# A change to a kernel

A Trainium2 kernel in raw Bass. Each change is traced through the code before it is run; then its result is given, and at the end why.

## The inputs

From the reference program:

~~~python
D_MODEL = 1024
BATCH = 1
SEQ = 256
DEPTH = 2
N_A_LAYERS = DEPTH // 2
N_B_LAYERS = DEPTH - N_A_LAYERS
D_FF = 2816
CHUNK = 128
GMLP_HALF = 2 * D_MODEL
GMLP_GROUPS = 16
GMLP_GROUP_DIM = GMLP_HALF // GMLP_GROUPS
N_HEADS = 8
QK_NOPE = 128
QK_ROPE = 64
V_DIM = 128
KV_RANK = 256
Q_RANK = 512
Q_BLOCK = 128
ROPE_THETA = 10000.0
RMS_EPS = 1e-6
LN_EPS = 1e-5
NEG_INF = -1e30
DEPTH_2 = 1
RET_HEADS = 4
RET_DK = 64
RET_DV = 128
RET_QK = RET_HEADS * RET_DK
RET_V = RET_HEADS * RET_DV
FOX_HEADS = 8
FOX_DH = 64
FOX_W = FOX_HEADS * FOX_DH
D_FF_2 = -(-8 * D_MODEL // (3 * 256)) * 256
ROPE_BASE = 10000.0
EPS = 1e-6
IN_SIZES = (RET_QK, RET_QK, RET_V, RET_V, FOX_W, FOX_W, FOX_W, FOX_HEADS, D_MODEL, D_MODEL)
IN_COLS = sum(IN_SIZES)
_drawn_inputs = setup_inputs
def setup_inputs(seed=0):
    out = dict(first_inputs(seed))
    for name, value in second_inputs(seed + 1).items():
        if name != "x":
            out[name + "_2"] = value
    return out
def setup_inputs(seed=0):
    import zlib
    import numpy as np
    out = dict(_drawn_inputs(seed))
    spreads = {}
    factors = {'ffn_post_g': 3.545,
     'mix_pre_g': 2.775,
     'gmlp_ln_g': 6.568,
     'gmlp_ln_b': 6.641,
     'gmlp_b_s': 4.179,
     'kv_norm_g': 4.416,
     'kv_a_norm_g': 4.601,
     'mla_q_norm_g': 8.0,
     'g_mix_2': 6.411,
     'g_ret_norm_2': 8.0,
     'g_fox_q_2': 8.0,
     'g_fox_k_2': 8.0,
     'g_ffn_2': 7.154}
    for name, (base, spread) in spreads.items():
        noise = np.random.default_rng([zlib.crc32(name.encode()), seed]).standard_normal(out[name].shape)
        drawn = base * np.exp(spread * noise) if base else spread * noise
        out[name] = __import__('jax').numpy.asarray(drawn.astype(out[name].dtype))
    for name, factor in factors.items():
        out[name] = (out[name] * factor).astype(out[name].dtype)
    return out
~~~

## The kernel

This version passes the check below. Parts that the changes do not touch are left out, as marked.

~~~python
from contextlib import ExitStack
import math
import numpy as np
import concourse.bass as bass
from concourse import mybir
ALU = mybir.AluOpType
ACT = mybir.ActivationFunctionType
AX_X = mybir.AxisListType.X
F32 = mybir.dt.float32
F32R = mybir.dt.float32r
I32 = mybir.dt.int32
P = 128
BANK = 512
SLOTS = 6
# ... lines 15 to 36 left out
    half = rope // 2
# ... lines 38 to 47 left out
def build(nc, a, out):
    S, D = a["x"].shape[1:]
    TT = S // P
# ... lines 51 to 58 left out
    R_Q = a["mla_q_norm_g"].shape[1]
    ROPE = a["w_dkv"].shape[1] - R_KV
    H = 8
# ... lines 62 to 73 left out
    with ctx:
# ... lines 75 to 77 left out
        def sem(name):
            if name not in sems:
                sems[name] = ctx.enter_context(nc.semaphore(name))
            return sems[name]
# ... lines 82 to 95 left out
        half_neg = sb("half_neg", [P, 40])
# ... lines 97 to 101 left out
        ps = ctx.enter_context(nc.psum_tensor("ps", [P, 8, BANK], F32))
# ... lines 103 to 123 left out
        qlat = view(5248, TT, R_Q)
        qnt = view(6272, H, S)
# ... lines 126 to 128 left out
        p_sb = view(10880, 3, 3 * P)
        pt_sb = view(12032, 2, 3 * P)
# ... lines 131 to 174 left out
        def st(name, n=1):
            if name not in cols:
                cols[name] = (at[0], n)
                at[0] += n
                assert at[0] <= 400
            c, n = cols[name]
            return stat[:, c:c + n]
# ... lines 182 to 221 left out
        slot_used = [sem(f"slot_used{i}") for i in range(SLOTS)]
        W_OUT = [0, 1, 2, 3, 4, 5] + [2, 3, 4, 5, 0, 1] + [2, 3, 4, 5]
        DKV = [0, 1, 2, 3]
        UKV = [4, 5, 2, 3]
        DQ = [0, 1, 2, 3]
        UQ = [4, 5, 0, 1, 2, 3, 4, 5]
        WO = [0, 1, 4, 5, 2, 3, 4, 5]
        RET_O = [4, 5, 0, 1]
        FOX_O = [4, 5, 2, 3]
        OUT2 = [0, 1, 4, 5, 2, 3, 4, 5]
        MIX2 = [Z_GT, Z_QR, Z_QF, Z_KF, Z_VR, Z_VF, Z_AR, Z_AR + BANK, Z_AF, Z_AF + BANK]
# ... lines 233 to 239 stand in the diff
            use = [0] * SLOTS
            def take(s):
                use[s] += 1
                return use[s] - 1
            def load(s, n, first, second):
                if not (isinstance(n, int) and n == 0):
                    sp.wait_ge(lo_done[s], n)
                for dst, src in (first, second):
# ... lines 248 to 263 left out
            def ffn_rest(w_gate, w_up, w_down, between=(), following=None):
# ... lines 265 to 270 left out
                parts = len(between) + 1
                for part in range(parts):
# ... lines 273 to 277 left out
                    if part < len(between):
                        between[part]()
# ... lines 280 to 283 left out
                for f in range(2):
                    for half in range(2):
                        cut = slice(half * BANK, (half + 1) * BANK)
# ... lines 287 to 289 left out
            def ffn(w_gate, w_up, w_down, between=(), following=None):
                ffn_first(w_gate, w_up)
                ffn_rest(w_gate, w_up, w_down, between, following)
            def tile512(s, n, w, col):
                load(s, n, (pair(s)[:, 0, :], w[:, 2 * s, bass.ds(col, BANK)]),
                     (pair(s)[:, 1, :], w[:, 2 * s + 1, bass.ds(col, BANK)]))
            def wide(w, col0, tiles):
                base = list(use)
                with sp.Fori(0, tiles) as i:
                    for s in range(4):
                        tile512(s, i + base[s], w, i * BANK + col0)
# ... lines 301 to 343 left out
            wide(w_in, HALF + BANK, 1)
# ... lines 345 to 372 left out
            for i, s in enumerate(UQ):
                w = uq[:, i % 4, (i // 4) * 768:(i // 4 + 1) * 768]
                load(s, take(s), (raw[:, s, 0:384], w[:, 0:384]), (raw[:, s, 384:768], w[:, 384:768]))
            all_rows(WO, chunked(a["mla_w_o"][0]))
# ... lines 377 to 415 left out
            for t in range(TT):
                for half in range(2):
                    sp.wait_ge(sem("h_new"), 29 + 2 * t + half)
                    cut = slice(half * BANK, (half + 1) * BANK)
# ... lines 420 to 422 left out
        def _(pool):
# ... lines 424 to 428 left out
            step(nc.gpsimd.memset(half_neg[:], -0.5))
# ... lines 430 to 444 left out
        def _(act):
            use = [0] * SLOTS
            seen = {}
# ... lines 448 to 451 left out
            def high(s, n, gain=None, width=None, each=None):
                act.wait_ge(raw_in[s], n * 32 + 32)
                if not (isinstance(n, int) and n == 0):
                    act.wait_ge(slot_used[s], n)
# ... lines 456 to 464 left out
            def take(s):
                use[s] += 1
                return use[s] - 1
            def highs(slots, gain=None, width=None):
                for s in slots:
                    high(s, take(s), gain, width)
# ... lines 471 to 475 left out
            def tile0():
                act.wait_ge(sem("tile0_done"), count("tile0_done"))
            def ffn_first(name, pre):
# ... lines 479 to 485 left out
                act.wait_ge(slot_used[3], use[3])
                gated_tile(1, pre)
                more(3)
            def ffn_rest(name, pre, then=None):
                base, b = [n - 1 for n in use], seen.get("hid_full", 0)
                def turned_hidden(j):
                    act.wait_ge(sem("hid_full"), j + (b + 1))
                    nc.scalar.copy(hthi[:].rearrange("p c n -> p (c n)"), ps[:, 6, :]).then_inc(sem("ht_high"), 1)
                def turned_tile(t):
# ... lines 495 to 499 left out
                    for f in range(2 * t):
                        act.wait_ge(*latest(4 + f))
                        nc.scalar.copy(hthi[:, f, cut], ps[:, 6 + f, 0:P]).then_inc(sem("ht_high"), 1)
                turned_hidden(0)
                with act.Fori(1, NF - 1) as j:
                    for s in range(3):
                        high(s, j + base[s], name)
                    act.wait_ge(slot_used[3], j + base[3])
# ... lines 508 to 517 left out
                for f in range(2):
                    act.wait_ge(sem(f"end_in{f}"), 32 * n)
                    nc.scalar.copy(xhi[:, f, :], xraw[:, f, :]).then_inc(sem("x_high"), 1)
# ... lines 521 to 523 left out
                last = slot_used[3], use[3]
# ... lines 525 to 535 left out
            def latest(s):
                return slot_used[s], use[s]
            def squares(src, name, t, part):
                if sum_before[name]:
                    act.wait_ge(sem("sum_ready"), sum_before[name])
                nc.scalar.activation(sq_out[:, 0:src.shape[-1]] if part is None
                                     else sq_out[:, part * BANK:(part + 1) * BANK], src, ACT.Square,
# ... lines 543 to 547 left out
            def h_squares(name, t):
                count("h_new", 2)
                act.wait_ge(sem("h_new"), seen["h_new"])
                squares(h[:, t, :], f"{name}{t}", t, None)
            def flip_high(t, bank, at=0):
                act.wait_ge(sem("flip_full"), count("flip_full"))
                nc.scalar.copy(kthi[:, at:at + 4, t * P:(t + 1) * P], ps[:, bank, :].rearrange("p (c n) -> p c n", c=4)
                               ).then_inc(sem("flip_high"), 1)
            def after_ffn(post, pre, rest):
                acc_squares(post, 0, 0)
                tile0()
# ... lines 559 to 562 left out
                flip_high(0, 6)
                flip_high(0, 7, 4)
# ... lines 565 to 567 left out
                flip_high(1, 6)
                flip_high(1, 7, 4)
                h_squares(pre, 1)
            def after_rows(post, pre, done, then):
# ... lines 572 to 575 left out
                else:
                    acc_squares(post, 0, 0)
                    tile0()
# ... lines 579 to 581 left out
                flip_high(0, 6)
                if post:
                    acc_squares(post, 1, 0)
                flip_high(0, 7, 4)
# ... lines 586 to 589 left out
                nc.scalar.activation(st("table"), half_neg[:, 0:1], ACT.Silu)
                flip_high(1, 6)
                flip_high(1, 7, 4)
                h_squares(pre, 1)
            def wide(pairs, gain, root, func, dst, then, opening, between=None):
                base = list(use)
                def tile(i, par, more, first=False):
                    def evacuate(t):
                        return nc.scalar.activation(dst(t, i * 1024 + par * BANK), ps[:, 4 + 2 * par + t, :], func,
                                                    scale=st(f"r_{root}{t}"))
                    if first:
                        act.wait_ge(*rooted(root + "0"))
                        tile0()
# ... lines 603 to 607 left out
                    act.wait_ge(slot_used[3], i * 2 + (base[3] + par))
# ... lines 609 to 614 left out
                tile(0, 0, more(0, 0), opening)
                tile(0, 1, more(0, 1))
                if between:
                    between()
# ... lines 619 to 630 left out
            flip_high(0, 6)
            flip_high(0, 7, 4)
            act.wait_ge(sem("gcol_ready"), 1)
            highs([0, 1, 2, 3], "ffn00")
            act.wait_ge(sem("x_in1"), 16)
            squares(h[:, 1, :], "pre_ffn001", 1, None)
            flip_high(1, 6)
            flip_high(1, 7, 4)
            ffn_first("ffn00", "pre_ffn00")
            highs([4, 5])
# ... lines 641 to 646 left out
            def spatial_weights():
                for r in range(GROUPS // 4):
                    act.wait_ge(sem("wst_full"), r + 1)
                    nc.scalar.copy(wst[:, 4 * r:4 * r + 4, :].rearrange("p g t -> p (g t)"), ps[:, r, :]
                                   ).then_inc(sem("wst_ready"), 1)
            wide(4, "mix0", "pre_mix0", ACT.Gelu_apprx_tanh, lambda t, c: vu[:, t, bass.ds(c, BANK)], following(), True,
                 spatial_weights)
            highs([4, 5])
            for r in range(GROUPS // 2):
                act.wait_ge(sem("flip_full"), count("flip_full"))
                nc.scalar.copy(kthi[:, 2 * r:2 * r + 2, :].rearrange("p c n -> p (c n)"), ps[:, 6 + r % 2, :]
                               ).then_inc(sem("flip_high"), 1)
                if r >= 2 and r < 7:
                    highs(W_OUT[2 * r + 2:2 * r + 4])
# ... lines 661 to 663 left out
            highs([4, 5])
# ... lines 665 to 667 left out
            def ukv_high(i):
                high(UKV[i], take(UKV[i]), width=UNIT, each=gain_col["kva"] + i % 2)
# ... lines 670 to 674 left out
            tile0()
# ... lines 676 to 685 left out
            nc.scalar.copy(kthi[:, 8:10, :].rearrange("p c n -> p (c n)"), ps[:, 6, :]).then_inc(sem("flip_high"), 1)
            act.wait_ge(sem("krt_full"), 1)
            for e in range(2):
                own = slice(64 * e, 64 * e + 64)
                nc.scalar.copy(krt2[own, e, :], ps[own, 7, 0:S]).then_inc(sem("krt_ready"), 1)
# ... lines 691 to 697 left out
            for half in range(2):
                for b in range(2):
                    act.wait_ge(sem("knt_full"), 2 * half + b + 1)
                    nc.scalar.copy(knt[:, 4 * half + 2 * b:4 * half + 2 * b + 2, :].rearrange("p c n -> p (c n)"),
                                   ps[:, 4 + b, :]).then_inc(sem("knt_ready"), 1)
                if half == 0:
                    highs([4, 5])
# ... lines 705 to 707 left out
            after_ffn("post_ffn10", "pre_mix1", rest)
            def uq_high(i):
                high(UQ[i], take(UQ[i]), width=768, each=gain_col["q"] + i % 4)
            def q_out(t):
                act.wait_ge(*rooted(f"pre_mix1{t}"))
                nc.scalar.activation(qlat[:, t, :], ps[:, 4 + t, :], ACT.Copy,
                                     scale=st(f"r_pre_mix1{t}")).then_inc(sem("qlat_ready"), 1)
            def q_squares(t):
# ... lines 716 to 750 stand in the diff
                        for t in range(TT):
                            blk = probs[:, i % 3, 0:P] if t == 0 else probs[:, i % 3, P:3 * P]
# ... lines 753 to 758 stand in the diff
                                       ).then_inc(sem(kind + "_pt_ready"), 1)
                        if after:
                            after(i - 1)
            def outputs_high(i):
                act.wait_ge(sem("flip_full"), count("flip_full"))
                nc.scalar.copy(kthi[:, i:i + 2, :].rearrange("p c n -> p (c n)"), ps[:, 7, :]
# ... lines 765 to 779 stand in the diff
            ffn_first("ffn11", "pre_ffn11")
            highs([4, 5])
            rest = ffn_rest("ffn11", "pre_ffn11", following("mix2"))
            after_ffn("post_ffn11", "pre_mix2", rest)
            act.wait_ge(sem("f_gained"), 1)
            act.wait_ge(*latest(4))
            nc.scalar.copy(f_high_low[:, :, 0:8], raw[:, 4, 0:8 * KC].rearrange("p (c n) -> p c n", c=KC)
# ... lines 787 to 790 left out
            def mix2_out(n, t, func=ACT.Copy):
                return nc.scalar.activation(z[:, t, MIX2[n]:MIX2[n] + BANK], ps[:, MIX2_BANK[n] + t, :], func,
# ... lines 793 to 800 left out
            tile0()
# ... lines 802 to 808 left out
            for n in range(1, 4):
                for s in range(3):
                    more(s)
                if n == 3:
                    act.wait_ge(sem("logf_x"), 1)
                    nc.scalar.activation(logf[:, 1, :], logf[:, 1, :], ACT.Exp, scale=-1.0).then_inc(sem("logf_e"), 1)
# ... lines 815 to 817 left out
                for t in range(TT):
                    ins = mix2_out(n, t)
                    if n >= 2:
                        ins = nc.scalar.activation(fg[:, t, (n - 2) * BANK:(n - 1) * BANK], ps[:, MIX2_BANK[n] + t, :],
# ... lines 822 to 830 left out
            for r in range(2):
                act.wait_ge(sem("rqk_full"), r + 1)
                nc.scalar.copy(rqk_t[:, 2 * r:2 * r + 2, :].rearrange("p c n -> p (c n)"), ps[:, r, :]
# ... lines 834 to 851 left out
            nc.scalar.activation(st("table"), half_neg[:, 0:1], ACT.Exp)
            highs(RET_O[0:2])
            mix2_half(6, 0)
            fox_turned(1, 0, qpad)
            def fox_exp(i):
                act.wait_ge(sem("fox_max_ready"), i + 1)
                for t in range(TT):
                    blk = p2_sb[:, i % 3, 0:P] if t == 0 else p2_sb[:, i % 3, P:3 * P]
                    k = t * H + i
                    ins = nc.scalar.activation(blk, blk, ACT.Exp, bias=st(f"fox_nmax{i}", TT)[:, t:t + 1],
                                               accum_out=st("fox_sums", TT * H)[:, k:k + 1])
                ins.then_inc(sem("fox_exp_done"), 1)
            def fox_probs(i):
                act.wait_ge(sem("fox_pt_full"), i + 1)
                nc.scalar.copy(pt2_sb[:, i % 2, :], ps[:, 6, 0:3 * P]).then_inc(sem("fox_pt_ready"), 1)
            def flip_high_pair(c, bank):
                act.wait_ge(sem("flip_full"), count("flip_full"))
                nc.scalar.copy(kthi[:, c:c + 2, :].rearrange("p c n -> p (c n)"), ps[:, bank, :]
                               ).then_inc(sem("flip_high"), 1)
# ... lines 871 to 873 left out
            for i in range(H):
                if i >= 2:
                    fox_probs(i - 2)
                if i % 2 == 0:
# ... lines 878 to 885 left out
                    else:
                        highs(RET_O[2:3])
                        fox_exp(i)
                        highs(RET_O[3:4])
                        highs(FOX_O[2:3])
                        mix2_half(n, 1)
                        highs(FOX_O[3:4])
                else:
                    fox_exp(i)
                    if i == 1:
                        flip_high(0, 2, 8)
                        flip_high(1, 3, 8)
# ... lines 898 to 900 left out
            highs(FOX_O[0:1])
# ... lines 902 to 906 left out
            highs(FOX_O[1:2])
            sigmoid(Z_AF, 0)
            flip_high_pair(14, 6)
            highs(OUT2[0:2])
            sigmoid(Z_AF, 1)
            highs(OUT2[2:4])
            count("tile0_done")
            flip_high(0, 4)
            flip_high(0, 5, 4)
            flip_high(1, 6)
            flip_high(1, 7, 4)
            highs(OUT2[4:6])
            highs(OUT2[6:8])
            after_rows(None, "pre_ffn2", None, following("ffn2"))
            ffn_first("ffn2", "pre_ffn2")
            highs([4, 5])
            ffn_rest("ffn2", "pre_ffn2")
        @block.vector
        def _(dve):
            use = [0] * SLOTS
            seen = {}
            own = [0]
            def count(name, by=1):
                seen[name] = seen.get(name, 0) + by
                return seen[name]
# ... lines 932 to 938 left out
            def low(s, n, gain=None, width=None, each=None):
                dve.wait_ge(hi_done[s], n + 1)
                if gain is not None:
                    for c in range(2):
                        cut, k = slice(c * BANK, c * BANK + (width or BANK)), gain_col[gain] + 2 * s + c
                        ins = nc.vector.scalar_tensor_tensor(out=wlo[:, s, cut], in0=raw[:, s, cut], scalar=gcol[:, k:k + 1],
                                                             in1=f32(whi[:, s, cut]), op0=ALU.mult, op1=ALU.subtract)
                elif each is not None:
                    ins = nc.vector.scalar_tensor_tensor(out=wlo[:, s, 0:width], in0=raw[:, s, 0:width],
                                                         scalar=gcol[:, each:each + 1], in1=f32(whi[:, s, 0:width]),
                                                         op0=ALU.mult, op1=ALU.subtract)
                else:
                    w = slice(0, width or UNIT)
                    ins = nc.vector.tensor_tensor(wlo[:, s, w], raw[:, s, w], f32(whi[:, s, w]), ALU.subtract)
                ins.then_inc(lo_done[s], 1)
            def take(s):
                use[s] += 1
                return use[s] - 1
            def lows(slots, gain=None, width=None):
                for s in slots:
                    low(s, take(s), gain, width)
            def following(gain=None, width=None):
                return lambda s: low(s, take(s), gain, width)
# ... lines 962 to 1040 left out
            def tile0():
                dve.wait_ge(sem("tile0_done"), count("tile0_done"))
            def flip_low(t, bank, at=0):
                dve.wait_ge(sem("flip_high"), count("flip_high"))
                cut = slice(t * P, (t + 1) * P)
                nc.vector.tensor_tensor(ktlo[:, at:at + 4, cut], ps[:, bank, :].rearrange("p (c n) -> p c n", c=4),
                                        f32(kthi[:, at:at + 4, cut]), ALU.subtract).then_inc(sem("kt_ready"), 1)
            def flip_low_pair(c, bank):
                dve.wait_ge(sem("flip_high"), count("flip_high"))
                nc.vector.tensor_tensor(ktlo[:, c:c + 2, :].rearrange("p c n -> p (c n)"), ps[:, bank, :],
                                        f32(kthi[:, c:c + 2, :]).rearrange("p c n -> p (c n)"), ALU.subtract
                                        ).then_inc(sem("kt_ready"), 1)
# ... lines 1053 to 1066 left out
            def after_rows(post, k, done, then):
                def renewed(t):
                    if post:
                        renew(post, t)
                    else:
                        for half in range(2):
                            cut = slice(half * BANK, (half + 1) * BANK)
# ... lines 1074 to 1081 left out
                else:
                    tile0()
                renewed(0)
                then(2)
                flip_low(0, 6)
                then(3)
                flip_low(0, 7, 4)
# ... lines 1089 to 1094 left out
                flip_low(1, 6)
                flip_low(1, 7, 4)
# ... lines 1097 to 1150 left out
            flip_low(0, 6)
            flip_low(0, 7, 4)
            lows([0, 1, 2, 3], "ffn00")
            flip_low(1, 6)
            flip_low(1, 7, 4)
            ffn_first("ffn00", "pre_ffn00")
            lows([4, 5])
# ... lines 1158 to 1163 left out
            V_TILES = HALF // BANK
            for k in range(2 * V_TILES):
                if k + 1 < 2 * V_TILES:
                    lows([0, 1, 2, 3], "mix0")
                else:
                    lows([0, 1, 2, 3])
                if k < V_TILES:
                    dve.wait_ge(sem("wide_read"), 2 + k + 1)
                    for t in range(TT):
                        mark(nc.vector.bn_stats(st("bn", 48)[:, (4 * t + k) * 6:(4 * t + k) * 6 + 6],
                                                v_sb[:, t, k * BANK:(k + 1) * BANK]))
# ... lines 1175 to 1202 left out
            for r in range(GROUPS // 2):
# ... lines 1204 to 1206 left out
                if r == 0:
                    lows([4, 5])
                if r >= 2 and r < 7:
                    lows(W_OUT[2 * r + 2:2 * r + 4])
# ... lines 1211 to 1213 left out
            lows([4, 5])
# ... lines 1215 to 1219 left out
            def ukv_low(i):
                low(UKV[i], take(UKV[i]), width=UNIT, each=gain_col["kva"] + i % 2)
# ... lines 1222 to 1251 left out
            for half in range(2):
                dve.wait_ge(*v_done[half])
                nc.vector.tensor_copy(v_mla[:, :, half * 512:(half + 1) * 512], ps[:, 6:8, :]).then_inc(sem("v_read"), 1)
                if half == 0:
                    lows([4, 5])
            more(2)
            more(3)
            rest = ffn_rest("ffn10", "pre_kv", following("mix1"))
            after_ffn("post_ffn10", 3, rest)
            def uq_low(i):
                low(UQ[i], take(UQ[i]), width=768, each=gain_col["q"] + i % 4)
            uq_low(0)
# ... lines 1264 to 1271 stand in the diff
            def rotate_queries(half):
                dve.wait_ge(sem("qrope_full"), half + 1)
                for t in range(TT):
                    rotate(qrope[:, t, 4 * half:4 * half + 4, :],
                           ps[:, ROPE_BANK[half], t * 256:t * 256 + 256].rearrange("p (h r) -> p h r", h=4),
                           rcos[:, t, :], rsin[:, t, :], 4, rope_t)
                settle()
# ... lines 1279 to 1282 left out
            def mask_max(kind, i, bank, dst):
                mx = st(f"{kind}_mx{i % 2}", TT)
# ... lines 1285 to 1288 left out
                ins.then_inc(sem(kind + "_masked"), 1)
                dve.wait_ge(sem(kind + "_masked"), i + 1)
                return mx
            def softmax(kind, probs, after):
                def masked(i):
                    dve.wait_ge(sem(kind + "_scores_full"), i + 1)
                    if i >= 3:
                        dve.wait_ge(sem(kind + "_pt_full"), i - 2)
                    mx = mask_max(kind, i, 4 + i % 2, probs[:, i % 3, :])
                    nc.vector.tensor_tensor(st(f"{kind}_nmax{i}", TT), mx, st("q_nscale", TT), ALU.mult
                                            ).then_inc(sem(kind + "_max_ready"), 1)
                def normed(i):
                    dve.wait_ge(sem(kind + "_exp_done"), i + 1)
                    rcp = st(f"{kind}_rcp{i % 2}", TT)
                    mark(nc.vector.reciprocal(rcp, st(f"{kind}_sum{i % 2}", TT)))
                    settle()
                    nc.vector.tensor_scalar(probs[:, i % 3, 0:P], probs[:, i % 3, 0:P], rcp[:, 0:1], None, ALU.mult)
                    nc.vector.tensor_scalar(probs[:, i % 3, P:3 * P], probs[:, i % 3, P:3 * P], rcp[:, 1:2], None,
                                            ALU.mult).then_inc(sem(kind + "_p_ready"), 1)
                masked(0)
                for i in range(H):
                    if i + 1 < H:
                        masked(i + 1)
                    normed(i)
                    if i >= 1:
                        after(i - 1)
                after(H - 1)
# ... lines 1316 to 1324 stand in the diff
            dve.wait_ge(sem("mask_in"), 16)
            dve.wait_ge(*rooted("q0"))
            dve.wait_ge(*rooted("q1"))
            for t in range(TT):
                mark(nc.vector.tensor_scalar(st("q_scale", TT)[:, t:t + 1], st(f"r_q{t}"), MLA_SCALE, None, ALU.mult))
                mark(nc.vector.tensor_scalar(st("q_nscale", TT)[:, t:t + 1], st(f"r_q{t}"), -MLA_SCALE, None, ALU.mult))
            settle()
            softmax("mla", p_sb, between_heads)
            flip_low_pair(H - 2, 7)
            done = latest(WO[-1])
            after_rows("post_mix1", 4, done, following("ffn11"))
            ffn_first("ffn11", "pre_ffn11")
            lows([4, 5])
# ... lines 1338 to 1349 left out
            lows([0, 1, 2, 3], "mix2")
            lows([0, 1, 2, 3], "mix2")
# ... lines 1352 to 1358 left out
            lows([0, 1, 2, 3], "mix2")
# ... lines 1360 to 1378 left out
            lows([0, 1, 2], "mix2")
# ... lines 1380 to 1383 left out
            lows([3], "mix2")
# ... lines 1385 to 1414 left out
            lows([0, 1, 2, 3], "mix2")
# ... lines 1416 to 1428 left out
            lows([0, 1, 2, 3], "mix2")
# ... lines 1430 to 1449 left out
            lows(RET_O[0:2])
# ... lines 1451 to 1470 left out
            for i in range(H):
# ... lines 1472 to 1481 left out
                if i in (0, 2, 4):
                    lows([0, 1, 2, 3], "mix2")
                if i == 1:
                    flip_low(0, 2, 8)
                    flip_low(1, 3, 8)
                if i == 6:
                    lows(RET_O[2:4])
                    yr_done = latest(RET_O[3])
                    lows(FOX_O[2:4])
            fox_out(0)
            lows(FOX_O[0:1])
            flip_low_pair(12, 0)
            lows(FOX_O[1:2])
# ... lines 1495 to 1497 left out
            lows(OUT2[0:2])
# ... lines 1499 to 1503 left out
            for t in range(TT):
                zf = z[:, t, Z_AF:Z_AF + D]
                if t == 0:
                    tile0()
# ... lines 1508 to 1514 left out
                if t == 0:
                    lows(OUT2[2:4])
                    flip_low(0, 4)
                    flip_low(0, 5, 4)
            flip_low(1, 6)
            flip_low(1, 7, 4)
            lows(OUT2[4:6])
            lows(OUT2[6:8])
# ... lines 1523 to 1525 left out
            lows([4, 5])
            ffn_rest("ffn2", "pre_ffn2")
            for t, done in enumerate(((sem("tile0_done"), count("tile0_done")), (sem("down_done"), 5))):
                for half in range(2):
# ... lines 1530 to 1533 left out
                    cut = slice(half * BANK, (half + 1) * BANK)
# ... lines 1535 to 1537 left out
        def _(pe):
            use = [0] * SLOTS
            seen = {}
            def count(name, by=1):
                seen[name] = seen.get(name, 0) + by
                return seen[name]
# ... lines 1544 to 1554 left out
            def made(s, n):
                pe.wait_ge(lo_done[s], n + 1)
            def take(s):
                use[s] += 1
                return use[s] - 1
# ... lines 1560 to 1563 left out
            def flip(t, src, banks=(6, 7), ready=None):
                for b, bank in enumerate(banks):
                    if ready:
                        ready(b)
                    turn(bank, lambda c: src(4 * b + c, t)).then_inc(sem("flip_full"), 1)
                    count("kt_ready")
            def flip_h(k, t):
# ... lines 1571 to 1574 left out
                        pe.wait_ge(sem(f"x_in{t}"), 16)
                flip(t, lambda c, t: h[:, t, c * P:(c + 1) * P], ready=renewed)
            def tile_product(n_of, bank=4):
                for s in range(4):
                    made(s, n_of(s))
                    for c in range(2):
                        k = 2 * s + c
                        for t in range(TT):
# ... lines 1583 to 1589 stand in the diff
                        made(s, n_of(s))
                        if s % 2 == 0:
# ... lines 1592 to 1597 stand in the diff
                            ins = product(ps[:, 4 + t, 0:width], kt(kc, t), rhs, kc == 0, kc == KC - 1)
                        if t:
                            ins.then_inc(slot_used[s], 1)
                    if t == 0:
                        ins.then_inc(sem("tile0_done"), 1)
            def row_half(s, c, t, half, first, last):
                rhs = slot(s, lambda x: x[:, half * BANK:(half + 1) * BANK])
                return product(ps[:, 2 * t + half, :], kt(c, t), rhs, first, last)
            def row_chunk(s, c, t, first, last):
                for half in range(2):
                    ins = row_half(s, c, t, half, first, last)
                return ins
            def row_unit(slots, c, last):
                s = slots[c]
                made(s, take(s))
                for t in range(TT):
                    ins = row_chunk(s, c, t, c == 0, last)
                ins.then_inc(slot_used[s], 1)
            def end_rows(slots, chunks, k, turned=0):
                tail = range(chunks - 4, chunks)
                for t in range(TT):
                    for c in tail[:2]:
                        if t == 0:
                            made(slots[c], take(slots[c]))
                        ins = row_chunk(slots[c], c, t, c == 0, False)
                        if t:
                            ins.then_inc(slot_used[slots[c]], 1)
                    for half in range(2):
                        for c in tail[2:]:
                            if t == 0 and half == 0:
                                made(slots[c], take(slots[c]))
                                if turned:
                                    pe.wait_ge(sem("kt_ready"), turned)
# ... lines 1631 to 1633 left out
                            if t and half:
                                ins.then_inc(slot_used[slots[c]], 1)
# ... lines 1636 to 1643 left out
            def ffn_first(k):
                opening(k, lambda s: use[s])
                for s in range(4):
                    take(s)
            def ffn_rest(following=None):
                b, b_ht = seen.get("hid_ready", 0), seen.get("ht_low", 0)
# ... lines 1650 to 1655 left out
                def down_half(f, t, half, first=False):
                    rhs = slot(4 + f, lambda x: x[:, half * BANK:(half + 1) * BANK])
# ... lines 1658 to 1662 left out
                def down(j, first=False):
                    pe.wait_ge(sem("ht_low"), j + (b_ht + 1))
                    for f in range(2):
                        made(4 + f, j + base[4 + f])
                        for t in range(TT):
                            ins = down_chunk(f, t, first)
                        ins.then_inc(slot_used[4 + f], 1)
                def gate_up(j, t):
                    for s in range(4):
                        made(s, j + base[s])
                        for c in range(2):
                            k = 2 * s + c
                            ins = product(ps[:, 4 + t, :], kt(k, t), slot(s, lambda x: x[:, c * BANK:(c + 1) * BANK]),
                                          k == 0, k == KC - 1)
                        if t:
                            ins.then_inc(slot_used[s], 1)
# ... lines 1679 to 1690 left out
                def last_half(t, half):
                    cut = slice(half * BANK, (half + 1) * BANK)
# ... lines 1693 to 1699 left out
                for f in range(2):
                    made(4 + f, last - 1 + base[4 + f])
# ... lines 1702 to 1713 left out
                for f in range(2):
                    down_chunk(f, 1).then_inc(slot_used[4 + f], 1)
# ... lines 1716 to 1724 left out
            def wide(pairs, k=None, between=None):
                base, b = list(use), seen.get("wide_read", 0)
                def tile(i, par, first=False):
                    pe.wait_ge(sem("wide_read"), i * 2 + (b + par + 1))
                    if first:
                        opening(k, lambda s: base[s])
# ... lines 1731 to 1734 left out
                if between:
                    between()
# ... lines 1737 to 1766 left out
            def gmlp_out(r):
                pe.wait_ge(sem("kt_ready"), kt_base + r + 1)
                for c in (2 * r, 2 * r + 1):
                    s = W_OUT[c]
                    made(s, take(s))
                    for t in range(TT):
                        ins = row_chunk(s, c, t, c == 0, False)
                    ins.then_inc(slot_used[s], 1)
            spatial(0)
            spatial(1)
            kt_base = seen["kt_ready"]
            for r in range(GROUPS // 2):
                pe.wait_ge(sem("mixed"), r + 1)
                if r >= 2:
                    pe.wait_ge(sem("kt_ready"), kt_base + r - 1)
# ... lines 1782 to 1790 left out
            pe.wait_ge(sem("kt_ready"), kt_base + GROUPS // 2 - 1)
            count("kt_ready", GROUPS // 2)
# ... lines 1793 to 1795 left out
            opening(3, lambda s: use[s], width=R_KV + ROPE)
# ... lines 1797 to 1811 left out
            pe.wait_ge(sem("kt_ready"), count("kt_ready"))
            pe.wait_ge(sem("krt_ready"), 4)
            pe.wait_ge(sem("hid_ready"), seen["hid_ready"] + TT)
            for half in range(2):
                units = UKV[2 * half:2 * half + 2]
                for s in units:
                    made(s, take(s))
# ... lines 1819 to 1828 left out
                    pe.wait_ge(sem("v_read"), 1)
                for t in range(TT):
                    for c, s in enumerate(units):
                        ins = product(ps[:, 6 + t, :], kt(8 + c, t),
                                      slot(s, lambda x: x.rearrange("p (h n) -> p h n", h=4)[:, :, P:2 * P]), c == 0, c == 1)
                        if t == TT - 1:
                            ins.then_inc(slot_used[s], 1)
# ... lines 1836 to 1867 stand in the diff
                    for t in range(TT):
                        at_ = 4 * half + 2 * c
                        ins = nc.tensor.transpose(ps[:, 0, c * S + t * P:c * S + t * P + P],
                                                  qrope[:, t, at_:at_ + 2, :].rearrange("p h r -> p (h r)"), ident[:])
# ... lines 1872 to 1879 stand in the diff
                    if i >= 1:
                        pe.wait_ge(sem(kind + "_pt_ready"), i)
                    turn(6, lambda b: probs[:, i % 3, b * P:(b + 1) * P], 3).then_inc(sem(kind + "_pt_full"), 1)
                for i in range(H + 3):
                    if i < H:
                        if i >= 2:
                            pe.wait_ge(sem(kind + "_masked"), i - 1)
                        scores(i).then_inc(sem(kind + "_scores_full"), 1)
                    if 2 <= i < H + 2:
                        turn_probs(i - 2)
                    filler(i)
                    if i >= 3:
                        pe.wait_ge(sem(kind + "_pt_ready"), i - 2)
# ... lines 1893 to 1900 stand in the diff
                    keys, q = slice(0, (t + 1) * P), slice(t * P, (t + 1) * P)
                    nc.tensor.matmul(dst, qnt[:, i, q], knt[:, i, keys], start=True, stop=False)
                    ins = nc.tensor.matmul(dst, qrt[:, i // 2, q], krt2[:, i % 2, keys], start=False, stop=True)
                return ins
            def mla_output(i, pt):
                at_ = (i % 2) * S
                bank, v = 7, v_mla[:, :, i * P:(i + 1) * P]
                if i % 2 == 0 and i:
                    pe.wait_ge(sem("kt_ready"), kt_mla + i // 2)
                nc.tensor.matmul(ps[:, bank, at_:at_ + S], v[:, 0, :], pt[:, 0:S], start=True, stop=False)
# ... lines 1911 to 1929 stand in the diff
            ffn_first(5)
            ffn_rest(6)
            opening(6, lambda s: use[s])
            for s in range(4):
                take(s)
            def mix2_tile(n):
                if n >= 2:
# ... lines 1937 to 1940 left out
            def mix2_half(n, t):
                pe.wait_ge(sem("mix_read"), 2 * (n - (2 if n < 7 else 1)) + t + 1)
                for s in range(4):
                    made(s, use[s])
                    for c in range(2):
                        k = 2 * s + c
                        ins = product(ps[:, MIX2_BANK[n] + t, :], kt(k, t), slot(s, lambda x: x[:, c * BANK:(c + 1) * BANK]),
                                      k == 0, k == KC - 1)
                    if t:
                        ins.then_inc(slot_used[s], 1)
# ... lines 1951 to 1955 left out
            made(4, take(4))
# ... lines 1957 to 1966 left out
            ins.then_inc(slot_used[4], 1)
# ... lines 1968 to 2052 left out
            def rows_into(bank, s, c, k, t):
                for half in range(2):
                    rhs = slot(s, lambda x: x[:, half * BANK:(half + 1) * BANK])
                    ins = product(ps[:, bank[t] + half, :], kt(k + c, t), rhs, c == 0, c == 3)
                return ins
            def ret_rows(c):
                s = RET_O[c]
                made(s, take(s))
                for t in range(TT):
                    ins = rows_into(YR_BANK, s, c, 8, t)
                ins.then_inc(slot_used[s], 1)
            def flip_fox(half, bank):
# ... lines 2065 to 2069 left out
                count("kt_ready")
            def fox_filler(i):
                if i == 1:
                    for t in range(TT):
                        pe.wait_ge(sem("ro_ready"), t + 1)
                        flip(t, lambda c, t: ro_t[:, t, c * P:(c + 1) * P], (2 + t,))
                if i < 7:
                    mix2_half(6 + (i + 1) // 2, (i + 1) % 2)
                if i == 7:
                    pe.wait_ge(sem("kt_ready"), seen["kt_ready"])
# ... lines 2080 to 2091 left out
            def flip_merged(t):
                pe.wait_ge(sem("merged"), t + 1)
                flip(t, lambda c, t: fg[:, t, c * P:(c + 1) * P], (4 + 2 * t, 5 + 2 * t))
            fox_kt = seen["kt_ready"]
            for t in range(TT):
                for c in range(4):
                    if t == 0:
                        made(FOX_O[c], take(FOX_O[c]))
                        if c % 2 == 0:
                            pe.wait_ge(sem("kt_ready"), fox_kt - 1 + c // 2)
# ... lines 2102 to 2104 left out
                    if t:
                        ins.then_inc(slot_used[FOX_O[c]], 1)
                if t == 0:
                    ins.then_inc(sem("tile0_done"), 1)
            for t in range(TT):
                pe.wait_ge(sem("kt_ready"), fox_kt + 2 * t + 1)
                for c in range(4):
                    if t == 0:
                        made(OUT2[c], take(OUT2[c]))
                        if c == 2:
                            flip_merged(1)
                    ins = row_chunk(OUT2[c], c, t, c == 0, False)
                    if t:
                        ins.then_inc(slot_used[OUT2[c]], 1)
            pe.wait_ge(sem("kt_ready"), fox_kt + 4)
# ... lines 2120 to 2137 left out
~~~

## The check

Each version is built for the chip and then run in the instruction-level simulator with its race detector on. The run must end, and the outputs must be finite and agree with the reference within bounds. A version can fail by a data race, a semaphore race, a deadlock, NaN or inf, wrong values, a read of memory that it has not written, or a refusal by the build. The simulator fills memory that was never written with NaN and refuses most reads of bytes that still belong to an earlier tile.

## Change 1, to the kernel above

~~~diff
--- before.py
+++ after.py
@@ -233,7 +233,7 @@
         MIX2_BANK = [4, 6, 4, 6, 4, 6, 4, 4, 4, 4]
         FOX_TURN_BANK = ((0, 1), (6, 7))
         YR_BANK, YF_BANK = (2, 4), (0, 6)
-        ROPE_BANK, NOPE_BANK = (6, 2), ((4, 5), (1, 3))
+        ROPE_BANK, NOPE_BANK = (6, 2), ((4, 3), (1, 3))
         block = ctx.enter_context(nc.Block())
         @block.sync
         def _(sp):
@@ -716,35 +716,39 @@
                 act.wait_ge(sem("qlat_ready"), t + 1)
                 squares(qlat[:, t, :], f"q{t}", t, None)
             dq_done = latest(DQ[-1])
+            tile0()
+            q_out(0)
             uq_high(0)
             uq_high(1)
-            tile0()
-            q_out(0)
             q_squares(0)
             uq_high(2)
-            uq_high(3)
+            flip_high(0, 6)
             act.wait_ge(*dq_done)
             q_out(1)
-            flip_high(0, 6)
+            uq_high(3)
             flip_high(1, 7)
             q_squares(1)
             uq_high(4)
             uq_high(5)
-            def queries_out(half):
-                act.wait_ge(slot_used[UQ[4 * half + 3]], q_uses[half])
-                for b in range(2):
-                    nc.scalar.copy(qnt[:, 4 * half + 2 * b:4 * half + 2 * b + 2, :].rearrange("p c n -> p (c n)"),
-                                   ps[:, NOPE_BANK[half][b], :]).then_inc(sem("qnt_ready"), 1)
+            def queries_out(half, b):
+                if b == 0:
+                    act.wait_ge(sem("qnope_full"), half + 1)
+                else:
+                    act.wait_ge(slot_used[UQ[4 * half + 3]], q_uses[half])
+                nc.scalar.copy(qnt[:, 4 * half + 2 * b:4 * half + 2 * b + 2, :].rearrange("p c n -> p (c n)"),
+                               ps[:, NOPE_BANK[half][b], :]).then_inc(sem("qnt_ready"), 1)
             q_uses = [use[UQ[3]], use[UQ[7]] + 1]
-            queries_out(0)
+            queries_out(0, 0)
+            nc.scalar.activation(st("table"), half_neg[:, 0:1], ACT.Exp)
             def queries_turned(r):
                 act.wait_ge(sem("qrt_full"), r + 1)
                 nc.scalar.copy(qrt[:, 2 * r:2 * r + 2, :].rearrange("p c n -> p (c n)"), ps[:, 0, :]
                                ).then_inc(sem("qrt_ready"), 1)
             queries_turned(0)
+            queries_out(0, 1)
             uq_high(6)
             uq_high(7)
-            def exponentials(kind, scale_of, probs, turned_probs, sums_of, after=None):
+            def exponentials(kind, scale_of, probs, turned_probs, sums_of, after=None, between=None):
                 for i in range(H + 1):
                     if i < H:
                         act.wait_ge(sem(kind + "_max_ready"), i + 1)
@@ -753,6 +757,8 @@
                             ins = nc.scalar.activation(blk, blk, ACT.Exp, bias=st(f"{kind}_nmax{i}", TT)[:, t:t + 1],
                                                        scale=scale_of(t), accum_out=sums_of(i, t))
                         ins.then_inc(sem(kind + "_exp_done"), 1)
+                        if between:
+                            between(i)
                     if i >= 1:
                         act.wait_ge(sem(kind + "_pt_full"), i)
                         nc.scalar.copy(turned_probs[:, (i - 1) % 2, :], ps[:, 6, 0:3 * P]
@@ -765,15 +771,19 @@
                                ).then_inc(sem("flip_high"), 1)
             def between_heads(i):
                 if i == 1:
-                    queries_out(1)
+                    queries_out(1, 0)
                     queries_turned(1)
-                if i in (2, 3, 4):
-                    highs(WO[2 * i - 4:2 * i - 2])
+                    highs(WO[0:2])
                 if i in (2, 4, 6):
                     outputs_high(i - 2)
+                if i in (3, 4):
+                    highs(WO[2 * i - 4:2 * i - 2])
                 if i == H - 1:
                     highs(WO[6:8])
-            exponentials("mla", lambda t: st("q_scale", TT)[:, t:t + 1], p_sb, pt_sb, lambda i, t: st(f"mla_sum{i % 2}", TT)[:, t:t + 1], between_heads)
+            def last_queries(i):
+                if i == 4:
+                    queries_out(1, 1)
+            exponentials("mla", lambda t: st("q_scale", TT)[:, t:t + 1], p_sb, pt_sb, lambda i, t: st(f"mla_sum{i % 2}", TT)[:, t:t + 1], between_heads, last_queries)
             outputs_high(H - 2)
             done = latest(WO[-1])
             after_rows("post_mix1", "pre_ffn11", done, following("ffn11"))
@@ -1264,8 +1274,8 @@
             uq_low(1)
             count("tile0_done")
             uq_low(2)
+            flip_low(0, 6)
             uq_low(3)
-            flip_low(0, 6)
             flip_low(1, 7)
             uq_low(4)
             uq_low(5)
@@ -1316,9 +1326,11 @@
             def between_heads(i):
                 if i == 0:
                     rotate_queries(1)
+                if i == 1:
+                    lows(WO[0:2])
                 if i in (2, 4, 6):
                     flip_low_pair(i - 2, 7)
-                if i in (2, 3, 4):
+                if i in (3, 4):
                     lows(WO[2 * i - 4:2 * i - 2])
                 if i == H - 1:
                     lows(WO[6:8])
@@ -1583,7 +1595,7 @@
                             rhs = slot(s, lambda x: x[:, c * BANK:(c + 1) * BANK])
                             ins = product(ps[:, bank + t, :], kt(k, t), rhs, k == 0, k == KC - 1)
                     ins.then_inc(slot_used[s], 1)
-            def opening(k, n_of, width=BANK):
+            def opening(k, n_of, width=BANK, between=None):
                 base = seen["kt_ready"] - 2
                 for t in range(TT):
                     for s in range(4):
@@ -1592,6 +1604,8 @@
                             pe.wait_ge(sem("kt_ready"), base + 2 * t + s // 2 + 1)
                         if t == 0 and s == 3:
                             flip_h(k, 1)
+                        if t and s == 3 and between:
+                            between()
                         for c in range(2):
                             kc = 2 * s + c
                             rhs = slot(s, lambda x: x[:, c * BANK:c * BANK + width])
@@ -1836,32 +1850,39 @@
             pe.wait_ge(sem("knt_ready"), 4)
             pe.wait_ge(sem("v_read"), 2)
             ffn_rest(4)
-            opening(4, lambda s: use[s])
+            def flip_latent(t):
+                pe.wait_ge(sem("qlat_ready"), t + 1)
+                flip(t, lambda c, t: qlat[:, t, c * P:(c + 1) * P], (6 + t,))
+            opening(4, lambda s: use[s], between=lambda: flip_latent(0))
             for s in range(4):
                 take(s)
-            for t in range(TT):
-                pe.wait_ge(sem("qlat_ready"), t + 1)
-                flip(t, lambda c, t: qlat[:, t, c * P:(c + 1) * P], (6 + t,))
-            pe.wait_ge(sem("kt_ready"), seen["kt_ready"])
+            flip_latent(1)
+            latent_kt = seen["kt_ready"] - 2
             def q_rope(half):
                 units = UQ[4 * half:4 * half + 4]
                 for s in units:
                     made(s, take(s))
                 for t in range(TT):
+                    if half == 0:
+                        pe.wait_ge(sem("kt_ready"), latent_kt + t + 1)
                     for c, s in enumerate(units):
                         ins = product(ps[:, ROPE_BANK[half], t * 4 * ROPE:(t + 1) * 4 * ROPE], kt(c, t),
                                       slot(s, lambda x: x[:, 0:4 * QW].rearrange("p (h n) -> p h n", h=4)[:, :, P:QW]),
                                       c == 0, c == 3)
                 ins.then_inc(sem("qrope_full"), 1)
-            def q_nope(half, b):
+            def q_nope(half, b, between=None):
                 units = UQ[4 * half:4 * half + 4]
                 for e in range(2):
                     at_ = (2 * b + e) * QW
+                    if e and between:
+                        between()
                     for c, s in enumerate(units):
                         ins = product(ps[:, NOPE_BANK[half][b], e * S:(e + 1) * S], slot(s, lambda x: x[:, at_:at_ + P]), kt(c),
                                       c == 0, c == 3)
                         if b and e:
                             ins.then_inc(slot_used[s], 1)
+                if b == 0:
+                    ins.then_inc(sem("qnope_full"), 1)
             def turn_queries(half):
                 pe.wait_ge(sem("qrope_ready"), half + 1)
                 for c in range(2):
@@ -1872,8 +1893,7 @@
                 ins.then_inc(sem("qrt_full"), 1)
             q_rope(0)
             q_nope(0, 0)
-            q_nope(0, 1)
-            turn_queries(0)
+            q_nope(0, 1, lambda: turn_queries(0))
             def attention(kind, scores, output, probs, probs_ready, turned_probs, filler):
                 def turn_probs(i):
                     pe.wait_ge(sem(probs_ready), i + 1)
@@ -1893,8 +1913,9 @@
                         output(i - 3, turned_probs[:, (i - 3) % 2, :])
             def mla_scores(i):
                 bank = ps[:, 4 + i % 2, :]
+                if i % 2 == 0:
+                    pe.wait_ge(sem("qnt_ready"), i // 2 + 1)
                 if i == 4:
-                    pe.wait_ge(sem("qnt_ready"), 4)
                     pe.wait_ge(sem("qrt_ready"), 2)
                 for t in range(TT):
                     dst = bank[:, 0:P] if t == 0 else bank[:, P:3 * P]
@@ -1911,19 +1932,28 @@
                 ins = nc.tensor.matmul(ps[:, bank, at_ + P:at_ + S], v[:, 1, :], pt[:, S:3 * P], start=False, stop=True)
                 if i % 2:
                     ins.then_inc(sem("flip_full"), 1)
-            pe.wait_ge(sem("qnt_ready"), 2)
             pe.wait_ge(sem("qrt_ready"), 1)
             kt_mla = seen["kt_ready"]
             def mla_out(i):
                 if i == 1:
                     q_rope(1)
-                if 2 <= i < 4:
-                    q_nope(1, i - 2)
+                if i == 2:
+                    q_nope(1, 0)
                 if i == 3:
                     turn_queries(1)
-                if 6 <= i < 10:
-                    pe.wait_ge(sem("kt_ready"), kt_mla + (i - 6) // 2 + 1)
-                    row_unit(WO, i - 6, False)
+                if i == 4:
+                    q_nope(1, 1)
+                if i == 5:
+                    pe.wait_ge(sem("qnt_ready"), 4)
+                if 5 <= i < 8:
+                    pe.wait_ge(sem("kt_ready"), kt_mla + (i - 5) // 2 + 1)
+                    row_unit(WO, i - 5, False)
+                if i == 8:
+                    pe.wait_ge(sem("kt_ready"), kt_mla + 2)
+                    made(WO[3], take(WO[3]))
+                    row_chunk(WO[3], 3, 0, False, False)
+                if i == 9:
+                    row_chunk(WO[3], 3, 1, False, False).then_inc(slot_used[WO[3]], 1)
             attention("mla", mla_scores, mla_output, p_sb, "mla_p_ready", pt_sb, mla_out)
             pe.wait_ge(sem("kt_ready"), count("kt_ready", H // 2) - 1)
             end_rows(WO, H, 5, seen["kt_ready"])
~~~

### Trace

1. The diff, hunk by hunk.
- `NOPE_BANK[0]` becomes (4, 3): the second query bank of half 0 moves from PSUM bank 5 to bank 3.
- ACT: `q_out(0)` goes ahead of `uq_high(0)`, and `flip_high(0, 6)` ahead of the `dq_done` wait. `queries_out` is split by `b` with a new semaphore `qnope_full`. An Exp on `half_neg` into `st("table")` is added.
- ACT `exponentials` gains `between`. `queries_out(1, 1)` runs at head 4, and `highs(WO[0:2])` moves to i == 1.
- DVE: `flip_low(0, 6)` comes before `uq_low(3)`, and `lows(WO[0:2])` moves to i == 1.
- PE `opening` gains `between`, and `flip_latent(0)` runs inside it at t = 1, s = 3. `q_rope(0)` waits on `kt_ready` per tile. `turn_queries(0)` sits inside `q_nope(0, 1)`.
- PE `mla_scores` waits `qnt_ready` at each even head. The fillers are rescheduled: `q_nope(1, 1)` at 4, WO rows at 5 to 9, with WO[3] split over 8 and 9.

2. Is bank 6 free when `flip_latent(0)` writes it inside the opening? With base = seen - 2, PE at t = 1, s = 2 has waited `kt_ready` >= base + 2 + 1 + 1 = base + 4. That covers `flip_low(1, 6)` and `flip_low(1, 7)` of the h flips, and each of those waited for its `flip_high`. Both readers of bank 6 are finished. The paused accumulation is in bank 5, so transposes in bank 6 do not touch its zero region.

3. Can PE stall for ever there? `flip_latent(0)` waits `qlat_ready` 1, which is `q_out(0)`. That needs `rooted("pre_mix10")` and `tile0()`, and `tile0_done` was incremented at the end of t = 0. ACT now reaches `q_out(0)` with no `uq_high` ahead of it. The lines that make the root are left out, but the change moves no root. The stall ends.

4. `flip_high(0, 6)` writes `kthi[:, 0:4, 0:P]` while PE may still run tile 1. Tile 1 reads `kt(kc, 1)`, columns P to 2P. The tile 0 readers ended before `tile0_done`, which ACT waited for. `flip_low(0, 6)` inherits that through `flip_high`. The tile 1 half is overwritten only after `flip_full` from `flip_latent(1)`, issued after all opening matmuls; the Trainium skill says that matmuls complete in program order.

5. Slot order: ACT runs uq 0, 1, 2, flip, 3, flip, and DVE has the same order. `uq_high(2)` is slot 0, whose `slot_used` increment comes at t = 1, s = 0, before the PE stall. `uq_high(3)` is slot 1, likewise. No cycle.

6. `q_rope(0)` at t = 0 writes bank 6 after `latent_kt + 1`. After `flip_latent(1)`, seen - 2 is the count before the two latent flips, so +1 is `flip_low(0, 6)`, the last reader of bank 6 and the producer of ktlo tile 0. At t = 1 it waits +2. `q_nope` reads both tiles after that. The counts agree.

7. Bank 3 in `q_nope(0, 1)`: it held the FFN accumulator for tile 1, half 1. `flip_h(k, 1)` passes `ready=renewed`, whose wait is partly left out; the opening's tile 1 also depends on the new h through `kt_ready`, and the DVE renewal that makes h reads the accumulator and needs the root of ACT's squares. So bank 3 has been read before tile 1 of the opening. Bank 4 for `q_nope(0, 0)` is freed by `qlat_ready`.

8. Inside `q_nope(0, 1)`, e = 0 closes its group (c == 3) before `turn_queries(0)` goes to bank 0. Then e = 1 starts in other columns of bank 3; clearing bits leaves e = 0's data intact. `turn_queries(0)` needs `rotate_queries(0)`, whose call is left out. Before the change ACT reached `uq_high(6)` only after `queries_turned(0)`, so DVE must already have rotated ahead of `uq_low(6)`; that dependence is unchanged. ACT's new order (0,0), turned, (0,1) matches PE's q_nope(0,0), turn, end of q_nope(0,1).

9. `qnope_full`: at b = 0 the last instruction has no `slot_used` increment, so it carries one increment, and its values are 1 and 2 for the halves. For b = 1 the wait on `slot_used[UQ[4 * half + 3]]` is met by the last unit at e = 1. `q_uses[1]` is `use[5] + 1`, with use 6 and 7 still to be taken; that formula is unchanged.

10. Scores. Head 0 waits `qnt_ready` 1, so bank 4 has been read and heads 0 and 1 are present. Head 1 uses bank 5, last read by `q_out(1)`, covered by `qlat_ready` 2. Heads 2, 4 and 6 wait 2, 3 and 4, in ACT's order of increments. Bank 6 for the first `turn_probs` was released by `qrope_ready` 1.

11. Attention by hand, first trips. PE 1: `q_rope(1)` needs uq 4 to 7, which ACT makes before exp 0. PE 2: scores 2, turn 0, `q_nope(1, 0)` to bank 1. ACT trip 2: exp 2, `pt_full` 2 (PE 3), then `qnope_full` 2 and `qrt_full` 2 (PE 3 filler, after DVE `rotate_queries(1)` in `after(0)`). PE 3's `pt_ready` 1 came from trip 1. DVE `lows(WO[0:2])` waits for the same ACT trip but comes after `normed(2)`, so PE 4 gets `p_ready` 3.

12. Middle trips. PE 4: scores 4 (`qnt_ready` 3, `qrt_ready` 2), turn 2, `q_nope(1, 1)` into bank 3; scores 2 had waited `qnt_ready` 2, so `queries_out(0, 1)` has read it. Does `outputs_high(0)` overwrite latent `kthi[:, 0:2]` too soon? `filler(4)` precedes `output(1)`, whose last matmul raises `flip_full`; the overwrite follows every reader. ACT trip 4: exp 4 needs masked 4 from PE 4's scores, then `queries_out(1, 1)`. PE 5 issues turn 3 (`pt_full` 4) before it waits `qnt_ready` 4, so trip 4 is not blocked.

13. WO rows start at PE 5 in banks 0 to 3: bank 0 freed by `qrt_ready` 2, 1 by `qnt_ready` 3, 2 by `qrope_ready` 2, 3 by the added wait for 4. `kt_ready` for trips 5, 6, 7, 8 is kt_mla + 1, 1, 2, 2, covering chunks 0 to 3. The +1 comes from DVE `after(2)`, after ACT trip 3, which needs only PE 4. The +2 comes from DVE `after(4)`, fed by `output(3)` at PE 6.

14. Last trips: WO[3] (slot 5) is made at 8, tile 1 and the increment come at 9. ACT `highs(WO[6:8])` in trip 8 waits for that increment and for `pt_full` 8, both at PE 9 ahead of `output(6)`. `output(6)` waits for kt_mla + 3, from DVE `after(6)`, fed by `output(5)` at PE 8. Closed.

15. The added Exp reads `half_neg`, set by an early Pool memset; its completion chain to ACT is in left-out lines, long before. `st("table")` is one column, already used under that name.

16. The riskiest new access is PE's write of bank 3 by the WO rows while `queries_out(1, 1)` reads it. The line `pe.wait_ge(sem("qnt_ready"), 4)` at i == 5 closes it. No fault was found in the printed lines. Left-out view overlaps and the DVE call order remain a small doubt. The forecast is a pass.

Verdict before the run: it passes the check (chance of passing: 88 in 100).

### Result

The version passed the check.

## Why change 1 passed

A near version failed with a data race:

~~~text
PsumBankConflict: PSUM bank conflict (core 0): Activation READ(ps) and the earlier PE WRITE(ps) both use PSUM bank 5, partitions 0-31, and nothing orders them: the earlier instruction is PE instruction #3496 and engine Activation is only synchronized with PE instructions through #3488.
Prior Instruction I-6827 :  PE Matmult out=[dt.float32@ps_set+2688:[[4096, 128], [1, 256]]] in=[dt.float32@arena_set+13056:[[16384, 128], [1, 256]], dt.float32@arena_set+9472:[[16384, 128], [1, 128]]] start_tensor_calc=False stop_tensor_calc=True tile_size=(128, 128) tile_position=(0, 0)  update:S[mla_scores_full]++1
[cut]
~~~

From that version to this one:

~~~diff
--- before.py
+++ after.py
@@ -234,5 +234,5 @@
         FOX_TURN_BANK = ((0, 1), (6, 7))
         YR_BANK, YF_BANK = (2, 4), (0, 6)
-        ROPE_BANK, NOPE_BANK = (6, 2), ((4, 5), (1, 3))
+        ROPE_BANK, NOPE_BANK = (6, 2), ((4, 3), (1, 3))
         block = ctx.enter_context(nc.Block())
         @block.sync
~~~

The place most easily broken is `queries_out(0, 1)`, which now runs after `queries_turned(0)`. The removed `pe.wait_ge(sem("qnt_ready"), 2)` kept every score behind both copies of half 0. Now `if i % 2 == 0:` lets head 0 start at `qnt_ready` 1, and head 1 adds no wait.

Head 1 writes `ps[:, 4 + i % 2, :]`, bank 5. The near version differs only in `NOPE_BANK`, whose half 0 ended in 5. Its message shows a PE write at element 2688 = 5·512 + 128, updating `mla_scores_full`. That is the t = 1 score of an odd head, likely head 1. The unordered Activation read of bank 5 is likely `queries_out(0, 1)`; the message does not name that instruction.

With `(4, 3)` the copy reads bank 3. The next writer of bank 3 is `q_nope(1, 1)` at `if i == 4:`, after scores 2 waited for `qnt_ready` 2. Bank 5's remaining earlier reader, `q_out(1)`, is behind `qlat_ready` 2.

The deciding rule is in the message, and the Trainium skill's PSUM page agrees: two engines on one bank and quadrant must be ordered, reads included. No chip run is shown.

The trace in hindsight. Step 10 decided it: head 1's bank 5 was "last read by `q_out(1)`", true only with the new bank 3. Step 12 closed bank 3's reuse through `qnt_ready` 2. Step 16 ranked the later bank 3 write by the WO rows as riskiest, while the near version broke at bank 5.

Steps 3, 7, 8 and 15 rested partly on left-out lines; the pass settles, for the simulator, the doubts about DVE call order and view overlaps.

To carry over. When one wait for several copies out of PSUM is split into per-use waits, list for each matmul that no longer waits for all copies which bank it writes, and check that no copy still pending reads that bank.
